# A change to a kernel

A Trainium2 kernel in Tile for eight cores. Each change is traced through the code before it is run; then its result is given, and at the end why.

## The inputs

From the reference program:

~~~python
D_MODEL = 1024
BATCH = 1
SEQ = 256
DEPTH = 2
N_HYB = (DEPTH + 1) // 2
N_REC = DEPTH // 2
NORM_EPS = 1e-6
CONV_K = 4
D_FF = 2816
D_SSM = D_MODEL
SSM_HEAD_DIM = 64
SSM_HEADS = D_SSM // SSM_HEAD_DIM
SSM_GROUPS = 2
SSM_STATE = 128
SSM_CONV_DIM = D_SSM + 2 * SSM_GROUPS * SSM_STATE
SSD_CHUNK = 128
FOX_HEAD_DIM = 128
FOX_HEADS = 8
D_FOX = FOX_HEADS * FOX_HEAD_DIM
Q_BLOCK = 128
HYB_IN = D_SSM + SSM_CONV_DIM + SSM_HEADS + 3 * D_FOX + FOX_HEADS
D_RNN = D_MODEL
RNN_BLOCKS = 8
RNN_BLOCK = D_RNN // RNN_BLOCKS
RG_LRU_C = 8.0
kernel_name = "hybrid_ssd_fox_rglru_macaron_sandwich"
~~~

The reference program's inputs, by name, type and shape, before any split over the cores:

~~~text
x: bfloat16 [1, 256, 1024]
norm_g: bfloat16 [2, 6, 1024]
ffn_w_in: bfloat16 [2, 2, 1024, 5632]
ffn_w_out: bfloat16 [2, 2, 2816, 1024]
hyb_w_in: bfloat16 [1, 1024, 5656]
ssm_conv_w: bfloat16 [1, 4, 1536]
ssm_conv_b: bfloat16 [1, 1536]
ssm_dt_bias: bfloat16 [1, 16]
ssm_a_log: bfloat16 [1, 16]
ssm_d: bfloat16 [1, 16]
ssm_norm_g: bfloat16 [1, 1024]
fox_b_f: bfloat16 [1, 8]
hyb_w_out: bfloat16 [1, 2048, 1024]
rec_w_in: bfloat16 [1, 1024, 2048]
rec_conv_w: bfloat16 [1, 4, 1024]
rec_conv_b: bfloat16 [1, 1024]
rec_w_a: bfloat16 [1, 8, 128, 128]
rec_b_a: bfloat16 [1, 1024]
rec_w_x: bfloat16 [1, 8, 128, 128]
rec_b_x: bfloat16 [1, 1024]
rec_lambda: bfloat16 [1, 1024]
rec_w_out: bfloat16 [1, 1024, 1024]
~~~

## The kernel

This version passes the check below. Parts that the changes do not touch are left out, as marked.

~~~python
import contextlib
import numpy as np
import concourse.bass as bass
from concourse import mybir
BF = mybir.dt.bfloat16
I32 = mybir.dt.int32
F32 = mybir.dt.float32
ALU = mybir.AluOpType
ACT = mybir.ActivationFunctionType
AX = mybir.AxisListType
ALL = ("core_a", "core_b", "hbm")
P = 128
NC = 8
NT = 128
TS = NT // NC
D = 1024
DC = 8
# ... lines 18 to 38 left out
def kernel(tc, ins, outs):
# ... lines 40 to 69 left out
    with (
        tc.sbuf_pool(name="wts", bufs=1) as W,
        tc.sbuf_pool(name="per", bufs=1) as S,
        tc.sbuf_pool(name="wk", bufs=2) as K,
        tc.psum_pool(name="ps", bufs=1) as PS,
    ):
        def st(shape, dt, name):
            return S.tile(shape, dt, name=name)
        one_buf = {"junk", "L1", "M1", "seg", "bc", "vt"}
        shared_tag = {"aa": "zc", "tta": "zz", "d1": "gmk", "ix": "gcx", "uu": "y2", "thr": "L", "x2": "sgx", "x3": "y1",
                      "hr": "ysm", "xc": "sqy", "sw": "lg", "dr": "sqy"}
        def kt(shape, dt, name, bufs=None):
            return K.tile(shape, dt, name=name, tag=shared_tag.get(name, name), bufs=1 if name in one_buf and name not in shared_tag else bufs)
        def mm_t(dt=F32, n=512, tag="mm", bufs=3):
            return PS.tile([P, n], dt, name=tag, tag=tag, bufs=bufs)
        xtok = [st([P, D], BF, f"xtok{h}") for h in range(2)]
        cbt = st([P, 528], BF, "cbt")
        gst = st([96, P], BF, "gst")
        xown = st([2 * TS, D], BF, "xown")
        nc.scalar.preload_act_table_set("natural_log_exp_and_others")
        nc.sync.dma_start(out=xtok[0][:], in_=ins["x"][0, 0:P, :])
# ... lines 91 to 96 stand in the diff
        nc.gpsimd.dma_start(out=pst[60:61, :], in_=ins["ssm_norm_g"][:, :])
        pid_s = nc.sync.partition_id()
        ident = cbt[:, 0:128]
        ones = cbt[:, 128:256]
        maskU = cbt[:, 256:384]
        sel = cbt[:, 384:400]
        win = {}
        wout = {}
        for i in range(2):
            win[i] = W.tile([P, DC, 2, FP], BF, name=f"win{i}")
            nc.vector.memset(win[i][:, :, :, FF:FP], 0.0)
            wout[i] = W.tile([P, 3, D], BF, name=f"wout{i}")
            nc.vector.memset(wout[i][96:128, 2, :], 0.0)
        todo = []
        def queue_load(dst, src, first):
            todo.append((dst, src, first))
        def load_now(n):
            for _ in range(n):
                dst, src, _f = todo.pop(0)()
                nc.sync.dma_start(out=dst, in_=src)
        def load_after(gate, n):
            for _ in range(n):
                dst, src, first = todo.pop(0)()
                nc.gpsimd.tensor_copy(out=first, in_=gate)
                nc.sync.dma_start(out=dst, in_=src)
        def queue_ffn(i):
            l, j = divmod(i, 2)
            src = ins["ffn_w_in"][l, j].rearrange("(c p) f -> p c f", p=P)
            wsrc = ins["ffn_w_out"][l, j]
# ... lines 126 to 131 left out
            def lout(k):
                if k == 0:
                    if i > 1:
                        wout[i] = wout[i - 2]
                o = wout[i]
                if k == 0:
                    return o[:, 0:2, :], wsrc[0:256, :].rearrange("(m p) f -> p m f", p=P), o[0:1, 0, 0:1]
                return o[0:96, 2, :], wsrc[256:352, :], o[0:1, 2, 0:1]
            todo.extend([lambda: lin(0), lambda: lin(1), lambda: lout(0), lambda: lout(1)])
        queue_ffn(0)
# ... lines 142 to 149 stand in the diff
        pstr = st([8, P], BF, "pstr")
        hs = st([P, 2], BF, "hs")
        nc.gpsimd.dma_start(out=hs[:], in_=ins["ssm_a_log"][0].partition_broadcast(P))
        bst = st([3, 1], BF, "bst")
        nc.gpsimd.dma_start(out=bst[0:2, :], in_=ins["ssm_dt_bias"][0].rearrange("(a b) -> a b", b=1))
        nc.gpsimd.dma_start(out=bst[2:3, :], in_=ins["fox_b_f"][0].rearrange("(a b) -> a b", b=1))
        nc.sync.dma_start(out=pstr[0:4, :], in_=ins["rec_conv_w"][0])
        for j, n in enumerate(("rec_conv_b", "rec_b_a", "rec_b_x", "rec_lambda")):
            nc.sync.dma_start(out=pstr[4 + j:5 + j, :], in_=ins[n][:, :])
        dsk = st([P, 1], BF, "dsk")
        for j in range(2):
            nc.gpsimd.dma_start(out=dsk[64 * j:64 * j + 64, :], in_=ins["ssm_d"][0, j:j + 1].partition_broadcast(64))
        cft = st([P, 259], F32, "cft")
        nc.sync.dma_start(out=cft[:], in_=cf_d[:, :])
        negm = cft[:, 0:128]
        gmask = cbt[:, 400:528]
        c3t = st([3, 516], F32, "c3t")
        nc.sync.dma_start(out=c3t[:], in_=c3_d[:, :])
        hw = ins["hyb_w_in"][0].rearrange("(c p) f -> p c f", p=P)
        hwin = W.tile([P, DC, 7, P], BF, name="hwin")
        wdf = W.tile([P, DC, 3], BF, name="wdf")
        nc.sync.dma_start(out=wdf[:, :, 0:2], in_=hw[:, :, bass.ds(pid_s * 2 + 2560, 2)])
        nc.sync.dma_start(out=wdf[:, :, 2:3], in_=hw[:, :, bass.ds(pid_s + 5648, 1)])
        hwout = W.tile([P, 2, D], BF, name="hwout")
        def simple(dst, src, first):
            todo.append(lambda: (dst, src, first))
# ... lines 176 to 180 left out
        for j in range(2):
            simple(hwout[:, j, :], ins["hyb_w_out"][0, bass.ds(pid_s * P + 1024 * j, P), :], hwout[0:1, j, 0:1])
# ... lines 183 to 185 left out
        rsrc = ins["rec_w_in"][0].rearrange("(c p) f -> p c f", p=P)
# ... lines 187 to 189 left out
        simple(rwa[:, 0, :], ins["rec_w_a"][0, 0], rwa[0:1, 0, 0:1])
        simple(rwa[:, 1, :], ins["rec_w_x"][0, 0], rwa[0:1, 1, 0:1])
        rwout = W.tile([P, D], BF, name="rwout")
        simple(rwout[:], ins["rec_w_out"][0], rwout[0:1, 0:1])
        queue_ffn(3)
        release = {
# ... lines 196 to 200 left out
        NS = 6
        snd = [[st([P, D + 2 * s], BF, f"snd{s}_{h}") for h in range(2)] for s in range(2)]
        rcv = [[st([P, D + 2 if s == 1 else D], BF, f"rcv{s}_{h}") for h in range(2)] for s in range(NS)]
        rcvF = [st([P, D], BF, f"rcvF{h}") for h in range(2)]
        agr = [[st([P, NC, P], BF, f"agr{s}_{h}") for h in range(2)] for s in range(NS - 1)]
        fin = [st([P, D], BF, f"fin{h}") for h in range(2)]
        shared = [t[:] for r in rcv for t in r] + [t[:] for r in agr for t in r] + [t[:] for t in fin] + [t[:] for t in rcvF]
        with tc.collective(replica_groups=[list(range(8))], shared_outs=shared, sems=4 * NS + 2) as cc:
            sem_i = [0]
            def exch(dst, src, **pat):
                s = cc.sems[sem_i[0]]
                sem_i[0] += 1
                inc = cc.remote_dma_broadcast_einops(dst, src, remote_sem=s, **pat)
                cc.wait_inc(s, inc, acquire=[dst])
# ... lines 215 to 220 left out
            def lut(**kw):
                with tc.issue_after(phase["ld"].ins) if phase["ld"] else contextlib.nullcontext():
                    phase["ops"].append(nc.scalar.activation(**kw))
            def new_phase(name):
                with contextlib.ExitStack() as stack:
                    for i in phase["ops"][-16:]:
                        stack.enter_context(tc.issue_after(i.ins))
                    phase["ld"] = nc.scalar.preload_act_table_set(name)
                phase["ops"] = []
            def newton_rsqrt(dst, v, y, t):
                hs_ = (slice(0, P // 2), slice(P // 2, P))
                nc.vector.tensor_scalar(out=y[:].bitcast(I32), in0=v[:].bitcast(I32), scalar1=-0.5, scalar2=1597463007.0, op0=ALU.mult, op1=ALU.add)
# ... lines 233 to 239 left out
            def warm(gate, n):
# ... lines 241 to 244 left out
            def gain_setup():
# ... lines 246 to 248 left out
            def gain_half():
                for l in range(2):
                    for j in (1, 5):
                        n = l * 6 + j
                        nc.vector.tensor_scalar(out=gT[:, n, :], in0=gT[:, n, :], scalar1=0.5, scalar2=None, op0=ALU.mult)
# ... lines 254 to 258 left out
            def x0_stat(h):
                junk = snd[0][h]
                ssum = kt([P, 1], F32, "ssum")
                if h == 0:
                    nc.scalar.activation(out=junk[:], in_=xtok[h][:], func=ACT.Square, accum_out=ssum[:])
                else:
                    nc.vector.scalar_tensor_tensor(out=junk[:], in0=xtok[h][:], scalar=1.0, in1=xtok[h][:], op0=ALU.mult, op1=ALU.mult, accum_out=ssum[:])
                r = kt([P, 1], F32, "r0")
                nc.scalar.activation(out=r[:], in_=ssum[:], func=ACT.Ln, scale=1.0 / D, bias=epsc[:])
                nc.scalar.activation(out=r[:], in_=r[:], func=ACT.Exp, scale=-0.5)
                dr = kt([P, P], BF, "dr")
                nc.vector.tensor_scalar(out=dr[:], in0=ident, scalar1=r[:], scalar2=None, op0=ALU.mult)
                x0_dr.append(dr)
            def x0_norm(h):
                dr = x0_dr[h]
                xt = st([P, DC, P], BF, f"xn0_{h}")
                xps = [mm_t(tag="y", bufs=2) for _ in range(2)] if h == 0 else [mm_t(tag=g, bufs=1) for g in ("yr", "ss2")]
                for c in range(DC):
                    nc.tensor.matmul(xps[c // 4][:, (c % 4) * P:(c % 4 + 1) * P], xtok[h][:, c * P:(c + 1) * P], dr[:], start=True, stop=True)
                nc.vector.tensor_tensor(out=xt[:, 0:4, :], in0=xps[0][:].rearrange("p (c t) -> p c t", c=4),
                                        in1=gT[:, 0, 0:4].unsqueeze(2).to_broadcast([P, 4, P]), op=ALU.mult)
                for c in (4, 5):
                    nc.scalar.activation(out=xt[:, c, :], in_=xps[1][:, (c - 4) * P:(c - 3) * P], func=ACT.Copy, scale=gT[:, 0, c:c + 1])
                nc.vector.tensor_tensor(out=xt[:, 6:8, :], in0=xps[1][:, 2 * P:4 * P].rearrange("p (c t) -> p c t", c=2),
                                        in1=gT[:, 0, 6:8].unsqueeze(2).to_broadcast([P, 2, P]), op=ALU.mult)
                xn0.append(xt)
# ... lines 285 to 305 left out
            def send(s, h, ys, copy0=nc.vector.tensor_copy):
                o = snd[s % 2][h]
                e0 = copy0(out=o[:, 0:512], in_=ys[0][:])
                e1 = nc.scalar.copy(out=o[:, 512:1024], in_=ys[1][:])
# ... lines 310 to 312 left out
            def ffn_pre(s, i, h):
                xin = act_in(s, h)
# ... lines 315 to 330 left out
                def silu(m):
                    gs = kt([P, P], F32, "h1", bufs=3)
# ... lines 333 to 377 left out
            def post(s, h, gpost, gnext, gnn):
# ... lines 379 to 389 left out
                yr = PS.tile([P, DC, TS], F32, name="yr", tag="yr", bufs=1)
# ... lines 391 to 423 left out
                if last:
# ... lines 425 to 429 left out
                    ob = snd[0][h][0:TS, :]
                    nc.vector.tensor_copy(out=ob[:, 0:512], in_=tps[0][:])
                    nc.scalar.copy(out=ob[:, 512:1024], in_=tps[1][:])
                    exch(fin[h][:], ob, repeat="R a f -> S (R a) f")
# ... lines 434 to 436 left out
                s2 = PS.tile([P, 3, TS], F32, name="s2", tag="ss2", bufs=1)
                for c in range(DC):
                    nc.tensor.matmul(s2[:].rearrange("p k t -> p (k t)"), ones, k[:, c, :, :].rearrange("p k t -> p (k t)"), start=(c == 0), stop=(c == DC - 1))
# ... lines 440 to 443 left out
                nc.vector.tensor_reduce(out=v2[:], in_=q[:].rearrange("p k t -> p t k"), axis=AX.X, op=ALU.add)
                xn = kt([P, DC, TS], F32, f"xres{h}", bufs=2)
                nc.vector.tensor_tensor(out=xn[:], in0=t[:], in1=x[:], op=ALU.add)
                r2 = kt([P, TS], F32, "r2")
                lut(out=r2[:], in_=v2[:], func=ACT.Ln, scale=1.0 / D, bias=epsc[:])
# ... lines 449 to 452 left out
                lut(out=r2[:], in_=r2[:], func=ACT.Exp, scale=-0.5)
                xb = kt([P, DC, TS], BF, "xb")
                nc.vector.tensor_tensor(out=xb[:], in0=t1[:], in1=r2[:].unsqueeze(1).to_broadcast([P, DC, TS]), op=ALU.mult)
                exch(agr[s][h][:], xb[:].rearrange("p c t -> p (c t)"), repeat="R p f -> S p R f")
                load_after(xb[0:1, 0, 0:1], release.get((s, "g", h), 0))
# ... lines 458 to 463 left out
            Xp = acol = b3 = cbuf = dcol = dgr = dgs = pT = ph = pps = rbuf = cl5 = pR = None
            def mixer_setup():
                nonlocal Xp, cbuf, dgs, pT, pps, rbuf
                pps = PS.tile([P, 16], F32, name="pps", tag="y", bufs=2)
                nc.tensor.matmul(pps[:], pst[:], psel[:], start=True, stop=True)
                pT = st([P, 16], F32, "pT")
                nc.vector.tensor_copy(out=pT[:], in_=pps[:])
                dgs = st([P, 15, P], BF, "dgs")
                for j in range(15):
                    nc.vector.tensor_scalar(out=dgs[:, j, :], in0=ident, scalar1=pT[:, j:j + 1], scalar2=None, op0=ALU.mult)
                cbuf = st([P, 3, 3 + 2 * P], BF, "cbuf")
                nc.vector.memset(cbuf[:, :, 0:3], 0.0)
                rbuf = st([P, 3 + 2 * P], BF, "rbuf")
                nc.vector.memset(rbuf[:, 0:3], 0.0)
                Xp = [st([P, 2, P], BF, f"Xp{h}") for h in range(2)]
                for h in range(2):
                    nc.vector.memset(Xp[h][:], 0.0)
            def mixer_setup2():
                nonlocal acol, b3, dcol
                b3 = st([3, 1], F32, "b3")
                nc.vector.tensor_tensor(out=b3[:], in0=bst[:], in1=c3t[:, 387:388], op=ALU.mult)
                nc.vector.tensor_tensor(out=wdf[:], in0=wdf[:], in1=cft[:, 256:259].unsqueeze(1).to_broadcast([P, DC, 3]), op=ALU.mult)
                acol = st([P, 2], F32, "acol")
                nc.scalar.activation(out=acol[:], in_=hs[:], func=ACT.Exp)
                nc.vector.tensor_scalar(out=acol[:], in0=acol[:], scalar1=-1.0, scalar2=None, op0=ALU.mult)
                dcol = st([P, 1], F32, "dcol")
                nc.vector.tensor_copy(out=dcol[:], in_=dsk[:])
            def rec_setup():
                nonlocal dgr, cl5, pR, ph
                ppr = PS.tile([P, 8], BF, name="ppr", tag="y", bufs=2)
                nc.tensor.transpose(ppr[:], pstr[:], ident[0:8, 0:8])
# ... lines 495 to 499 left out
                for j in range(5):
                    nc.vector.tensor_scalar(out=dgr[:, j, :], in0=ident, scalar1=pR[:, j:j + 1], scalar2=None, op0=ALU.mult)
                lb = st([P, 3], F32, "lb")
                nc.scalar.activation(out=lb[:, 0:1], in_=pR[:, 7:8], func=ACT.Abs)
                nc.scalar.activation(out=lb[:, 0:1], in_=lb[:, 0:1], func=ACT.Exp, scale=-1.0)
                nc.scalar.activation(out=lb[:, 0:1], in_=lb[:, 0:1], func=ACT.Ln, bias=1.0)
                nc.vector.tensor_scalar(out=lb[:, 1:2], in0=pR[:, 7:8], scalar1=-1.0, scalar2=0.0, op0=ALU.mult, op1=ALU.max)
                nc.vector.tensor_tensor(out=lb[:, 2:3], in0=lb[:, 0:1], in1=lb[:, 1:2], op=ALU.add)
                cl5 = st([P, 2], F32, "cl5")
                nc.vector.tensor_scalar(out=cl5[:, 0:1], in0=lb[:, 2:3], scalar1=-4.0, scalar2=None, op0=ALU.mult)
                nc.vector.tensor_scalar(out=cl5[:, 1:2], in0=lb[:, 2:3], scalar1=4.0, scalar2=None, op0=ALU.mult)
            sx = [st([P, 3, P], BF, f"sx{h}") for h in range(2)]
            qk = [st([P, 2, P], BF, f"qk{h}") for h in range(2)]
            vn = [st([P, P], BF, f"vn{h}") for h in range(2)]
            cols = [st([P, 6], F32, f"cols{h}") for h in range(2)]
            last0 = st([P, 3], F32, "last0")
            kb1 = st([P, 2 * P], F32, "kb1")
            kb0 = st([P, P], F32, "kb0")
            sndF = xtok
            sndS = snd[1]
# ... lines 520 to 525 stand in the diff
                def conv(o, j):
# ... lines 527 to 706 stand in the diff
                ps = mm_t()
                def proj(j):
                    for c in range(DC):
                        nc.tensor.matmul(ps[:, j * P:(j + 1) * P], rwin[:, c, j, :], xin(c), start=(c == 0), stop=(c == DC - 1))
                proj(1)
                t0 = h * P
                nc.scalar.copy(out=rbuf[:, 3 + t0:3 + t0 + P], in_=ps[:, P:2 * P])
                yield
                pc = mm_t()
                for k in range(4):
                    nc.tensor.matmul(pc[:, 0:P], dgr[:, k, :], rbuf[:, t0 + k:t0 + k + P], start=(k == 0), stop=False)
                nc.tensor.matmul(pc[:, 0:P], dgr[:, 4, :], ones, start=False, stop=True)
                xc = kt([P, P], BF, "xc")
                nc.scalar.copy(out=xc[:], in_=pc[:, 0:P])
# ... lines 721 to 729 left out
                def gate_in():
                    proj(0)
                    nc.scalar.copy(out=gsb[:], in_=ps[:, 0:P])
                    nc.scalar.activation(out=x2[:], in_=ps[:, 0:P], func=ACT.Square)
                    nc.gpsimd.tensor_scalar(out=x2[:], in0=x2[:], scalar1=0.044715, scalar2=1.0, op0=ALU.mult, op1=ALU.add)
                    nc.gpsimd.tensor_tensor(out=x3[:], in0=x2[:], in1=gsb[:], op=ALU.mult)
                def gates():
                    pg = mm_t()
                    for j in range(2):
                        nc.tensor.matmul(pg[:, j * P:(j + 1) * P], rwa[:, j, :], xc[:], start=True, stop=True)
                    lut(out=th[:, 0, :], in_=pg[:, 0:P], func=ACT.Tanh, scale=0.5, bias=ph[:, 5:6])
                    lut(out=th[:, 1, :], in_=pg[:, P:2 * P], func=ACT.Tanh, scale=0.5, bias=ph[:, 6:7])
                    lut(out=tt[:], in_=th[:, 0, :], func=ACT.Tanh, scale=cl5[:, 1:2], bias=cl5[:, 1:2])
                    lut(out=a[:], in_=th[:, 0, :], func=ACT.Exp, scale=cl5[:, 0:1], bias=cl5[:, 0:1])
                    nc.gpsimd.tensor_scalar(out=ix[:], in0=th[:, 1, :], scalar1=1.0, scalar2=None, op0=ALU.add)
                    nc.gpsimd.tensor_tensor(out=ix[:], in0=ix[:], in1=xc[:], op=ALU.mult)
                    nc.gpsimd.tensor_tensor(out=ix[:], in0=ix[:], in1=tt[:], op=ALU.mult)
                if h == 0:
# ... lines 748 to 750 left out
                    lut(out=tg[:], in_=x3[:], func=ACT.Tanh, scale=float(np.sqrt(2.0 / np.pi)))
                    yield
                else:
# ... lines 754 to 757 left out
                    lut(out=tg[:], in_=x3[:], func=ACT.Tanh, scale=float(np.sqrt(2.0 / np.pi)))
                d1 = kt([P, P], F32, "d1")
                nc.vector.scalar_tensor_tensor(out=d1[:], in0=tt[:], scalar=1.0, in1=tt[:], op0=ALU.add, op1=ALU.mult)
# ... lines 761 to 767 left out
                nc.gpsimd.tensor_scalar(out=tg[:], in0=tg[:], scalar1=1.0, scalar2=None, op0=ALU.add)
                nc.gpsimd.tensor_tensor(out=g2[:], in0=tg[:], in1=gsb[:], op=ALU.mult)
                nc.vector.tensor_tensor_scan(out=hsc[h][:], data0=a[:], data1=uu[:], initial=(0.0 if h == 0 else hsc[0][:, P - 1:P]), op0=ALU.mult, op1=ALU.add)
                hr = kt([P, P], BF, "hr")
                nc.vector.scalar_tensor_tensor(out=hr[:], in0=hsc[h][:], scalar=float(0.25 * np.sqrt(2.0)), in1=g2[:], op0=ALU.mult, op1=ALU.mult)
                yield
                ys = [mm_t(tag="y", bufs=2) for _ in range(2)]
                for n in range(2):
                    nc.tensor.matmul(ys[n][:], hr[:], rwout[:, n * 512:(n + 1) * 512], start=True, stop=True)
                send(s, h, ys, nc.vector.tensor_copy if h else nc.scalar.copy)
                yield
            gains = [((0, 1), (0, 2)), ((0, 3), (0, 4)), ((0, 5), (1, 0)), ((1, 1), (1, 2)), ((1, 3), (1, 4)), ((1, 5), None)]
            def post_gen(s, h):
                gp, gn = gains[s]
                return post(s, h, gp, gn, gains[s + 1][1] if s + 1 < len(gains) else None)
            def pre_gen(s, h):
                if s == 1:
                    return hyb_pre(s, h)
                if s == 4:
                    return rec_pre(s, h)
# ... lines 788 to 794 stand in the diff
            def low(fn):
                def go():
                    with tc.high_priority(offset=-250):
                        fn()
                return go
            def after_send(fn):
                def go():
                    with contextlib.ExitStack() as stack:
                        for i in pin:
                            stack.enter_context(tc.issue_after(i.ins))
                        fn()
# ... lines 806 to 817 stand in the diff
                ffn + "B*3 w2 a b*3 w2 b",
            ]
            manual = mybir.EngineType.DVE, mybir.EngineType.Activation, mybir.EngineType.Pool
            with tc.manual_schedule(engines={mybir.EngineType.PE}):
                prev = None
                for s in range(6):
                    streams = {"A": pre_gen(s, 0), "B": pre_gen(s, 1), "a": post_gen(s, 0), "b": post_gen(s, 1), "z": prev}
# ... lines 825 to 829 stand in the diff
~~~

## The check

Each version is built for the chip and then run in the instruction-level simulator with its race detector on. The run must end, and the outputs must be finite and agree with the reference within bounds. A version can fail by a data race, a semaphore race, a deadlock, NaN or inf, wrong values, a read of memory that it has not written, or a refusal by the build. The simulator fills memory that was never written with NaN and refuses most reads of bytes that still belong to an earlier tile. Tile gives a tile its slot at its first write; tiles of one tag take their slots in the order in which the code first writes them, while other ready work may be reordered; a deadlock over slots is found when the kernel is built.

## Change 1, to the kernel above

~~~diff
--- before.py
+++ after.py
@@ -91,6 +91,8 @@
         nc.sync.dma_start(out=cbt[:], in_=cb_d[:, :])
         nc.sync.dma_start(out=gst[:], in_=ins["norm_g"].rearrange("l j (c d) -> (l j c) d", d=P))
         pst = st([61, P], BF, "pst")
+        nc.sync.dma_start(out=pst[0:48, :], in_=ins["ssm_conv_w"][0].rearrange("k (j p) -> (k j) p", p=P))
+        nc.sync.dma_start(out=pst[48:60, :], in_=ins["ssm_conv_b"][0].rearrange("(j p) -> j p", p=P))
         pid_g = nc.gpsimd.partition_id()
         psel = st([61, 16], BF, "psel")
         nc.gpsimd.dma_start(out=psel[:], in_=sel_d[bass.ds(pid_g, 1)].rearrange("g r n -> (g r) n"))
@@ -142,8 +144,6 @@
         load_now(2)
         nc.sync.dma_start(out=xtok[1][:], in_=ins["x"][0, P:2 * P, :])
         load_now(2)
-        nc.sync.dma_start(out=pst[0:48, :], in_=ins["ssm_conv_w"][0].rearrange("k (j p) -> (k j) p", p=P))
-        nc.sync.dma_start(out=pst[48:60, :], in_=ins["ssm_conv_b"][0].rearrange("(j p) -> j p", p=P))
         for h in range(2):
             nc.sync.dma_start(out=xown[h * TS:(h + 1) * TS, :], in_=ins["x"][0, bass.ds(pid_s * TS + h * P, TS), :])
         grp = pid_s // 4
@@ -520,6 +520,16 @@
             def hyb_pre(s, h):
                 xin = act_in(s, h)
                 t0 = h * P
+                nk = (h + 1) * P
+                cl = cols[h]
+                kb = kb1 if h else kb0
+                T = {}
+                def tmp(name, shape, dt=F32, **kw):
+                    T[name] = kt(shape, dt, name, **kw)
+                    return T[name]
+                def ptile(key, tag, shape=(P, 512), dt=F32):
+                    T[key] = PS.tile(list(shape), dt, name=key, tag=tag, bufs={"mm": 3, "y": 2}.get(tag, 1))
+                    return T[key]
                 def proj(o, j):
                     for c in range(DC):
                         nc.tensor.matmul(o, hwin[:, c, j, :], xin(c), start=(c == 0), stop=(c == DC - 1))
@@ -527,180 +537,179 @@
                     for k in range(4):
                         nc.tensor.matmul(o, dgs[:, 4 * j + k, :], cbuf[:, j, t0 + k:t0 + k + P], start=(k == 0), stop=False)
                     nc.tensor.matmul(o, dgs[:, 12 + j, :], ones, start=False, stop=True)
-                p1 = mm_t()
-                for j in (1, 2):
-                    proj(p1[:, j * P:(j + 1) * P], j)
-                    if j == 1:
-                        yield
-                nc.scalar.copy(out=cbuf[:, 1:3, 3 + t0:3 + t0 + P], in_=p1[:, P:3 * P].rearrange("p (j t) -> p j t", j=2))
-                yield
-                p1x = PS.tile([P, P], F32, name="p1x", tag="y", bufs=2)
-                proj(p1x[:], 0)
-                nc.vector.tensor_copy(out=cbuf[:, 0, 3 + t0:3 + t0 + P], in_=p1x[:])
-                load_after(cbuf[0:1, 0, 3 + t0:4 + t0], release.get((s, "x", h), 0))
-                yield
-                pd = PS.tile([3, P], F32, name="pd", tag="y", bufs=2)
-                for c in range(DC):
-                    nc.tensor.matmul(pd[:], wdf[:, c, :], xin(c), start=(c == 0), stop=(c == DC - 1))
-                dtx = kt([3, P], F32, "dtx")
-                nc.scalar.activation(out=dtx[:], in_=pd[:], func=ACT.Identity, bias=b3[:])
-                ab = kt([3, P], F32, "ab")
-                lut(out=ab[:], in_=dtx[:], func=ACT.Abs)
-                mx0 = kt([3, P], F32, "mx0")
-                nc.vector.tensor_scalar(out=mx0[:], in0=dtx[:], scalar1=0.0, scalar2=None, op0=ALU.max)
-                yield
-                p2 = mm_t()
-                proj(p2[:, 0:P], 4)
-                proj(p2[:, P:2 * P], 5)
-                lut(out=ab[:], in_=ab[:], func=ACT.Exp, scale=-1.0)
-                lut(out=ab[:], in_=ab[:], func=ACT.Ln, bias=1.0)
-                nc.vector.tensor_copy(out=qk[h][:].rearrange("p j t -> p (j t)"), in_=p2[:, 0:2 * P])
-                dt3 = kt([3, P], F32, "dt3")
-                nc.vector.tensor_tensor(out=dt3[:], in0=mx0[:], in1=ab[:], op=ALU.add)
-                yield
-                pcb = mm_t()
-                for j in range(3):
-                    conv(pcb[:, j * P:(j + 1) * P], j)
-                gcb = kt([P, 3 * P], F32, "gcb", bufs=1)
-                sgb = kt([P, 3 * P], F32, "sgb", bufs=1)
-                cum3 = kt([3, P], F32, "cum3")
-                nc.vector.tensor_scalar(out=gcb[:], in0=pcb[:, 0:3 * P], scalar1=-43.0, scalar2=None, op0=ALU.max)
-                nc.vector.tensor_tensor_scan(out=cum3[:], data0=c3t[:, 388:516], data1=dt3[:], initial=0.0, op0=ALU.mult, op1=ALU.add)
-                yield
-                lut(out=sgb[:], in_=gcb[:], func=ACT.Exp, scale=-1.0)
-                p3 = mm_t()
-                proj(p3[:, 0:P], 6)
-                proj(p3[:, P:2 * P], 3)
-                vt = kt([P, P], BF, "vt")
-                zc = kt([P, P], F32, "zc")
-                zz = kt([P, P], F32, "zz")
-                lut(out=sgb[:], in_=sgb[:], func=ACT.Ln, bias=1.0)
-                nc.scalar.copy(out=vt[:], in_=p3[:, 0:P])
-                nc.vector.tensor_scalar(out=zc[:], in0=p3[:, P:2 * P], scalar1=-43.0, scalar2=None, op0=ALU.max)
-                lut(out=sgb[:], in_=sgb[:], func=ACT.Exp, scale=-1.0)
-                lut(out=zz[:], in_=zc[:], func=ACT.Exp, scale=-1.0)
-                nc.vector.tensor_tensor(out=sx[h][:, 1:3, :].rearrange("p j t -> p (j t)"), in0=sgb[:, P:3 * P], in1=gcb[:, P:3 * P], op=ALU.mult)
-                nc.gpsimd.tensor_tensor(out=sx[h][:, 0, :], in0=sgb[:, 0:P], in1=gcb[:, 0:P], op=ALU.mult)
-                yield
-                pcum = mm_t()
-                for j in range(3):
-                    nc.tensor.matmul(pcum[:, j * P:(j + 1) * P], c3t[:, j * P:(j + 1) * P], cum3[:], start=True, stop=True)
-                pcol = PS.tile([P, 6], F32, name="pcol", tag="y", bufs=2)
-                nc.tensor.matmul(pcol[:, 0:3], cum3[:], c3t[:, 384:387], start=True, stop=True)
-                nc.tensor.matmul(pcol[:, 3:6], dt3[:], c3t[:, 384:387], start=True, stop=True)
-                cl = cols[h]
-                nk = (h + 1) * P
-                kb = kb1 if h else kb0
-                lut(out=zz[:], in_=zz[:], func=ACT.Ln, bias=1.0)
-                nc.scalar.copy(out=cl[:], in_=pcol[:])
-                if h == 0:
-                    nc.scalar.copy(out=kb1[:, 0:P], in_=pcum[:, 2 * P:3 * P])
-                else:
-                    bc = kt([P, 2], F32, "bc")
-                    nc.vector.tensor_tensor(out=bc[:], in0=last0[:, 0:2], in1=cols[0][:, 0:2], op=ALU.subtract)
-                    nc.vector.tensor_tensor(out=bc[:], in0=bc[:], in1=acol[:], op=ALU.mult)
-                seg = kt([P, 2, P], F32, "seg")
-                for j in range(2):
-                    nc.vector.tensor_scalar(out=seg[:, j, :], in0=pcum[:, j * P:(j + 1) * P], scalar1=cl[:, j:j + 1], scalar2=0.0, op0=ALU.subtract, op1=ALU.max)
-                lut(out=zz[:], in_=zz[:], func=ACT.Exp, scale=-1.0)
-                L = kt([P, 2, P], F32, "L")
-                for j in range(2):
-                    lut(out=L[:, j, :], in_=seg[:, j, :], func=ACT.Exp, scale=acol[:, j:j + 1])
-                if h == 0:
-                    nc.vector.tensor_tensor(out=kb[:, 0:P], in0=pcum[:, 2 * P:3 * P], in1=negm, op=ALU.add)
-                    nc.vector.tensor_copy(out=last0[:], in_=pcum[:].rearrange("p (j t) -> p j t", t=P)[:, 0:3, P - 1])
-                else:
-                    nc.vector.scalar_tensor_tensor(out=kb[:, P:2 * P], in0=pcum[:, 2 * P:3 * P], scalar=last0[:, 2:3], in1=negm, op0=ALU.add, op1=ALU.add)
-                    L1 = kt([P, 2, P], F32, "L1")
+                def f_B():
+                    proj(ptile("p1", "mm")[:, P:2 * P], 1)
+                def f_C():
+                    proj(T["p1"][:, 2 * P:3 * P], 2)
+                    nc.scalar.copy(out=cbuf[:, 1:3, 3 + t0:3 + t0 + P], in_=T["p1"][:, P:3 * P].rearrange("p (j t) -> p j t", j=2))
+                def f_x():
+                    p1x = ptile("p1x", "y", (P, P))
+                    proj(p1x[:], 0)
+                    nc.vector.tensor_copy(out=cbuf[:, 0, 3 + t0:3 + t0 + P], in_=p1x[:])
+                def f_pd():
+                    pd = ptile("pd", "y", (3, P))
+                    for c in range(DC):
+                        nc.tensor.matmul(pd[:], wdf[:, c, :], xin(c), start=(c == 0), stop=(c == DC - 1))
+                    dtx, ab, mx0 = tmp("dtx", [3, P]), tmp("ab", [3, P]), tmp("mx0", [3, P])
+                    nc.scalar.activation(out=dtx[:], in_=pd[:], func=ACT.Identity, bias=b3[:])
+                    lut(out=ab[:], in_=dtx[:], func=ACT.Abs)
+                    nc.vector.tensor_scalar(out=mx0[:], in0=dtx[:], scalar1=0.0, scalar2=None, op0=ALU.max)
+                def f_dt():
+                    ab = T["ab"]
+                    lut(out=ab[:], in_=ab[:], func=ACT.Exp, scale=-1.0)
+                    lut(out=ab[:], in_=ab[:], func=ACT.Ln, bias=1.0)
+                def f_cs():
+                    dt3, cum3 = tmp("dt3", [3, P]), tmp("cum3", [3, P])
+                    nc.vector.tensor_tensor(out=dt3[:], in0=T["mx0"][:], in1=T["ab"][:], op=ALU.add)
+                    nc.vector.tensor_tensor_scan(out=cum3[:], data0=c3t[:, 388:516], data1=dt3[:], initial=0.0, op0=ALU.mult, op1=ALU.add)
+                def f_q():
+                    proj(ptile("p2", "mm")[:, 0:P], 4)
+                def f_k():
+                    proj(T["p2"][:, P:2 * P], 5)
+                    nc.vector.tensor_copy(out=qk[h][:].rearrange("p j t -> p (j t)"), in_=T["p2"][:, 0:2 * P])
+                def f_conv():
+                    pcb = ptile("pcb", "mm")
+                    for j in range(3):
+                        conv(pcb[:, j * P:(j + 1) * P], j)
+                    gcb = tmp("gcb", [P, 3 * P], bufs=1)
+                    tmp("sgb", [P, 3 * P], bufs=1)
+                    nc.vector.tensor_scalar(out=gcb[:], in0=pcb[:, 0:3 * P], scalar1=-43.0, scalar2=None, op0=ALU.max)
+                def f_e1():
+                    lut(out=T["sgb"][:], in_=T["gcb"][:], func=ACT.Exp, scale=-1.0)
+                def f_e2():
+                    lut(out=T["sgb"][:], in_=T["sgb"][:], func=ACT.Ln, bias=1.0)
+                def f_e3():
+                    lut(out=T["sgb"][:], in_=T["sgb"][:], func=ACT.Exp, scale=-1.0)
+                def f_cum():
+                    pcum, pcol = ptile("pcum", "mm"), ptile("pcol", "y", (P, 6))
+                    cum3 = T["cum3"]
+                    nc.tensor.matmul(pcol[:, 0:3], cum3[:], c3t[:, 384:387], start=True, stop=True)
+                    nc.tensor.matmul(pcol[:, 3:6], T["dt3"][:], c3t[:, 384:387], start=True, stop=True)
+                    for j in range(3):
+                        nc.tensor.matmul(pcum[:, j * P:(j + 1) * P], c3t[:, j * P:(j + 1) * P], cum3[:], start=True, stop=True)
+                    nc.scalar.copy(out=cl[:], in_=pcol[:])
+                def f_kb():
+                    pcum = T["pcum"]
+                    if h == 0:
+                        nc.vector.tensor_tensor(out=kb[:, 0:P], in0=pcum[:, 2 * P:3 * P], in1=negm, op=ALU.add)
+                        nc.vector.tensor_copy(out=last0[:], in_=pcum[:].rearrange("p (j t) -> p j t", t=P)[:, 0:3, P - 1])
+                        nc.scalar.copy(out=kb1[:, 0:P], in_=pcum[:, 2 * P:3 * P])
+                    else:
+                        nc.vector.scalar_tensor_tensor(out=kb[:, P:2 * P], in0=pcum[:, 2 * P:3 * P], scalar=last0[:, 2:3], in1=negm, op0=ALU.add, op1=ALU.add)
+                def f_seg():
+                    if h == 1:
+                        bc = tmp("bc", [P, 2])
+                        nc.vector.tensor_tensor(out=bc[:], in0=last0[:, 0:2], in1=cols[0][:, 0:2], op=ALU.subtract)
+                        nc.vector.tensor_tensor(out=bc[:], in0=bc[:], in1=acol[:], op=ALU.mult)
+                    seg = tmp("seg", [P, 2, P])
                     for j in range(2):
-                        lut(out=L1[:, j, :], in_=pcum[:, j * P:(j + 1) * P], func=ACT.Exp, scale=acol[:, j:j + 1], bias=bc[:, j:j + 1])
-                nc.gpsimd.tensor_tensor(out=zz[:], in0=zz[:], in1=zc[:], op=ALU.mult)
-                nc.gpsimd.tensor_scalar(out=zc[:], in0=zz[:], scalar1=pT[:, 15:16], scalar2=None, op0=ALU.mult)
-                yield
-                pS = mm_t()
-                for b in range(h + 1):
-                    nc.tensor.matmul(pS[:, b * P:(b + 1) * P], qk[h][:, 0, :], qk[b][:, 1, :], start=True, stop=True)
-                pv = PS.tile([P, P], BF, name="pv", tag="y", bufs=2)
-                nc.tensor.transpose(pv[:], vt[:], ident)
-                nc.scalar.copy(out=vn[h][:], in_=pv[:])
-                lg = kt([P, 2, P], F32, "lg")[:].rearrange("p b t -> p (b t)")
-                nc.vector.scalar_tensor_tensor(out=lg[:, 0:nk], in0=pS[:, 0:nk], scalar=float(128 ** -0.5), in1=kb[:, 0:nk], op0=ALU.mult, op1=ALU.add)
-                yield
-                pg = mm_t()
-                for b in range(h + 1):
-                    nc.tensor.matmul(pg[:, b * P:(b + 1) * P], sx[b][:, 1, :], sx[h][:, 2, :], start=True, stop=True)
-                px = PS.tile([P, P], BF, name="px", tag="y", bufs=2)
-                nc.tensor.transpose(px[:], sx[h][:, 0, :], ident)
-                for j in range(2):
-                    nc.scalar.activation(out=Xp[h][:, j, 64 * j:64 * j + 64], in_=px[:, 64 * j:64 * j + 64], func=ACT.Copy, scale=cl[:, 3 + j:4 + j])
-                gmk = kt([P, P], F32, "gmk")
-                nc.vector.tensor_tensor(out=gmk[:], in0=pg[:, h * P:(h + 1) * P], in1=maskU, op=ALU.mult)
-                mx = kt([P, 1], F32, "mx")
-                nc.vector.tensor_reduce(out=mx[:], in_=lg[:, 0:nk], axis=AX.X, op=ALU.max, negate=True)
-                pe = kt([P, 2 * P], F32, "pe")
-                rs = kt([P, 1], F32, "rs")
-                lut(out=pe[:, 0:nk], in_=lg[:, 0:nk], func=ACT.Exp, bias=mx[:], accum_out=rs[:])
-                M = kt([P, 2, P], BF, "M")
-                nc.vector.tensor_tensor(out=M[:], in0=L[:], in1=gmk[:].unsqueeze(1).to_broadcast([P, 2, P]), op=ALU.mult)
-                Ms = []
-                if h == 1:
-                    M1 = kt([P, 2, P], BF, "M1")
-                    nc.vector.tensor_tensor(out=M1[:], in0=L1[:], in1=pg[:, 0:P].unsqueeze(1).to_broadcast([P, 2, P]), op=ALU.mult)
-                    Ms.append((0, M1))
-                Ms.append((h, M))
-                ri = kt([P, 1], F32, "ri")
-                nc.vector.reciprocal(out=ri[:], in_=rs[:])
-                pn = kt([P, 2 * P], BF, "pn")
-                nc.vector.tensor_scalar(out=pn[:, 0:nk], in0=pe[:, 0:nk], scalar1=ri[:], scalar2=None, op0=ALU.mult)
-                yield
-                py = PS.tile([P, P], F32, name="py", tag="y", bufs=2)
-                n = 0
-                for b, m in Ms:
+                        nc.vector.tensor_scalar(out=seg[:, j, :], in0=T["pcum"][:, j * P:(j + 1) * P], scalar1=cl[:, j:j + 1], scalar2=0.0, op0=ALU.subtract, op1=ALU.max)
+                def f_L():
+                    L = tmp("L", [P, 2, P])
                     for j in range(2):
-                        nc.tensor.matmul(py[:], Xp[b][:, j, :], m[:, j, :], start=(n == 0), stop=(n == 2 * len(Ms) - 1))
-                        n += 1
-                y1 = kt([P, P], F32, "y1")
-                nc.vector.scalar_tensor_tensor(out=y1[:], in0=sx[h][:, 0, :], scalar=dcol[:], in1=py[:], op0=ALU.mult, op1=ALU.add)
-                yield
-                pt = PS.tile([P, 2 * P], BF, name="pt", tag="y", bufs=2)
-                for b in range(h + 1):
-                    nc.tensor.transpose(pt[:, b * P:(b + 1) * P], pn[:, b * P:(b + 1) * P], ident)
-                pts = kt([P, 2 * P], BF, "pts")
-                nc.vector.tensor_copy(out=pts[:, 0:nk], in_=pt[:, 0:nk])
-                ysm = kt([P, P], BF, "ysm")
-                nc.vector.tensor_tensor(out=ysm[:], in0=y1[:], in1=zc[:], op=ALU.mult)
-                y2 = kt([P, P], F32, "y2")
-                nc.vector.tensor_tensor(out=y2[:], in0=y1[:], in1=zz[:], op=ALU.mult)
-                sqy = kt([P, P], BF, "sqy")
-                nc.scalar.activation(out=sqy[:], in_=y2[:], func=ACT.Square)
-                yield
-                po = PS.tile([P, P], F32, name="po", tag="y", bufs=2)
-                for b in range(h + 1):
-                    nc.tensor.matmul(po[:], vn[b][:], pts[:, b * P:(b + 1) * P], start=(b == 0), stop=(b == h))
-                ob = kt([P, P], BF, "obh")
-                nc.scalar.copy(out=ob[:], in_=po[:])
-                yield
-                pr = PS.tile([P, 1], F32, name="pr", tag="ss", bufs=1)
-                ysS = [mm_t(tag="y", bufs=2) for _ in range(2)]
-                for n in range(2):
-                    nc.tensor.matmul(ysS[n][:], ysm[:], hwout[:, 0, n * 512:(n + 1) * 512], start=True, stop=True)
-                nc.tensor.matmul(pr[:], sqy[:], ones[:, 0:1], start=True, stop=True)
-                o = sndS[h]
-                nc.vector.tensor_copy(out=o[:, D:D + 1], in_=pr[:])
-                nc.scalar.copy(out=o[:, 512:1024], in_=ysS[1][:])
-                nc.vector.tensor_copy(out=o[:, 0:512], in_=ysS[0][:])
-                nc.vector.tensor_tensor(out=o[:, D + 1:D + 2], in0=pr[:], in1=o[:, D:D + 1], op=ALU.subtract)
-                exch(rcv[s][h][:], o[:], rearrange="R (S a) f -> S (R a) f")
-                yield
-                ysF = [mm_t(tag="y", bufs=2) for _ in range(2)]
-                for n in range(2):
-                    nc.tensor.matmul(ysF[n][:], ob[:], hwout[:, 1, n * 512:(n + 1) * 512], start=True, stop=True)
-                oF = sndF[h]
-                nc.vector.tensor_copy(out=oF[:, 0:512], in_=ysF[0][:])
-                nc.scalar.copy(out=oF[:, 512:1024], in_=ysF[1][:])
-                exch(rcvF[h][:], oF[:], rearrange="R (S a) f -> S (R a) f")
-                load_after(oF[0:1, 0:1], release.get((s, "a", h), 0))
-                yield
+                        lut(out=L[:, j, :], in_=T["seg"][:, j, :], func=ACT.Exp, scale=acol[:, j:j + 1])
+                def f_L1():
+                    L1 = tmp("L1", [P, 2, P])
+                    for j in range(2):
+                        lut(out=L1[:, j, :], in_=T["pcum"][:, j * P:(j + 1) * P], func=ACT.Exp, scale=acol[:, j:j + 1], bias=T["bc"][:, j:j + 1])
+                def f_v():
+                    proj(ptile("p3", "y")[:, 0:P], 6)
+                    nc.scalar.copy(out=tmp("vt", [P, P], BF)[:], in_=T["p3"][:, 0:P])
+                def f_z():
+                    proj(T["p3"][:, P:2 * P], 3)
+                    nc.vector.tensor_scalar(out=tmp("zc", [P, P])[:], in0=T["p3"][:, P:2 * P], scalar1=-43.0, scalar2=None, op0=ALU.max)
+                def f_z1():
+                    lut(out=tmp("zz", [P, P])[:], in_=T["zc"][:], func=ACT.Exp, scale=-1.0)
+                def f_z2():
+                    lut(out=T["zz"][:], in_=T["zz"][:], func=ACT.Ln, bias=1.0)
+                def f_z3():
+                    zz = T["zz"]
+                    lut(out=zz[:], in_=zz[:], func=ACT.Exp, scale=-1.0)
+                    nc.gpsimd.tensor_tensor(out=zz[:], in0=zz[:], in1=T["zc"][:], op=ALU.mult)
+                def f_pv():
+                    pv = ptile("pv", "y", (P, P), BF)
+                    nc.tensor.transpose(pv[:], T["vt"][:], ident)
+                    nc.scalar.copy(out=vn[h][:], in_=pv[:])
+                def f_sx():
+                    sgb, gcb = T["sgb"], T["gcb"]
+                    nc.gpsimd.tensor_tensor(out=sx[h][:, 0, :], in0=sgb[:, 0:P], in1=gcb[:, 0:P], op=ALU.mult)
+                    nc.vector.tensor_tensor(out=sx[h][:, 1:3, :].rearrange("p j t -> p (j t)"), in0=sgb[:, P:3 * P], in1=gcb[:, P:3 * P], op=ALU.mult)
+                def f_S():
+                    pS = ptile("pS", "mm")
+                    for b in range(h + 1):
+                        nc.tensor.matmul(pS[:, b * P:(b + 1) * P], qk[h][:, 0, :], qk[b][:, 1, :], start=True, stop=True)
+                    lg = tmp("lg", [P, 2, P])[:].rearrange("p b t -> p (b t)")
+                    nc.vector.scalar_tensor_tensor(out=lg[:, 0:nk], in0=pS[:, 0:nk], scalar=float(128 ** -0.5), in1=kb[:, 0:nk], op0=ALU.mult, op1=ALU.add)
+                    nc.vector.tensor_reduce(out=tmp("mx", [P, 1])[:], in_=lg[:, 0:nk], axis=AX.X, op=ALU.max, negate=True)
+                def f_pe():
+                    pe, rs = tmp("pe", [P, 2 * P]), tmp("rs", [P, 1])
+                    lg = T["lg"][:].rearrange("p b t -> p (b t)")
+                    lut(out=pe[:, 0:nk], in_=lg[:, 0:nk], func=ACT.Exp, bias=T["mx"][:], accum_out=rs[:])
+                def f_pn():
+                    ri, pn = tmp("ri", [P, 1]), tmp("pn", [P, 2 * P], BF)
+                    nc.vector.reciprocal(out=ri[:], in_=T["rs"][:])
+                    nc.vector.tensor_scalar(out=pn[:, 0:nk], in0=T["pe"][:, 0:nk], scalar1=ri[:], scalar2=None, op0=ALU.mult)
+                def f_G():
+                    pg = ptile("pg", "mm")
+                    for b in range(h + 1):
+                        nc.tensor.matmul(pg[:, b * P:(b + 1) * P], sx[b][:, 1, :], sx[h][:, 2, :], start=True, stop=True)
+                    nc.vector.tensor_tensor(out=tmp("gmk", [P, P])[:], in0=pg[:, h * P:(h + 1) * P], in1=maskU, op=ALU.mult)
+                def f_px():
+                    px = ptile("px", "y", (P, P), BF)
+                    nc.tensor.transpose(px[:], sx[h][:, 0, :], ident)
+                    for j in range(2):
+                        nc.scalar.activation(out=Xp[h][:, j, 64 * j:64 * j + 64], in_=px[:, 64 * j:64 * j + 64], func=ACT.Copy, scale=cl[:, 3 + j:4 + j])
+                def f_M():
+                    nc.vector.tensor_tensor(out=tmp("M", [P, 2, P], BF)[:], in0=T["L"][:], in1=T["gmk"][:].unsqueeze(1).to_broadcast([P, 2, P]), op=ALU.mult)
+                def f_M1():
+                    nc.vector.tensor_tensor(out=tmp("M1", [P, 2, P], BF)[:], in0=T["L1"][:], in1=T["pg"][:, 0:P].unsqueeze(1).to_broadcast([P, 2, P]), op=ALU.mult)
+                def f_pt():
+                    pt = ptile("pt", "y", (P, 2 * P), BF)
+                    for b in range(h + 1):
+                        nc.tensor.transpose(pt[:, b * P:(b + 1) * P], T["pn"][:, b * P:(b + 1) * P], ident)
+                    nc.vector.tensor_copy(out=tmp("pts", [P, 2 * P], BF)[:, 0:nk], in_=pt[:, 0:nk])
+                def f_po():
+                    po = ptile("po", "y", (P, P))
+                    for b in range(h + 1):
+                        nc.tensor.matmul(po[:], vn[b][:], T["pts"][:, b * P:(b + 1) * P], start=(b == 0), stop=(b == h))
+                    nc.scalar.copy(out=tmp("obh", [P, P], BF)[:], in_=po[:])
+                def f_py():
+                    py = ptile("py", "y", (P, P))
+                    Ms = [(h, "M")] + ([(0, "M1")] if h else [])
+                    for b, m in Ms:
+                        for j in range(2):
+                            nc.tensor.matmul(py[:], Xp[b][:, j, :], T[m][:, j, :], start=(b == h and j == 0), stop=(m == Ms[-1][1] and j == 1))
+                    nc.vector.scalar_tensor_tensor(out=tmp("y1", [P, P])[:], in0=sx[h][:, 0, :], scalar=dcol[:], in1=py[:], op0=ALU.mult, op1=ALU.add)
+                def f_ysm():
+                    nc.vector.scalar_tensor_tensor(out=tmp("ysm", [P, P], BF)[:], in0=T["y1"][:], scalar=pT[:, 15:16], in1=T["zz"][:], op0=ALU.mult, op1=ALU.mult)
+                    nc.vector.tensor_tensor(out=tmp("y2", [P, P])[:], in0=T["y1"][:], in1=T["zz"][:], op=ALU.mult)
+                def f_sqy():
+                    nc.scalar.activation(out=tmp("sqy", [P, P], BF)[:], in_=T["y2"][:], func=ACT.Square)
+                def f_oF():
+                    ysF = [mm_t(), mm_t()] if h else [mm_t(tag=g, bufs=1) for g in ("yr", "ss2")]
+                    for n in range(2):
+                        nc.tensor.matmul(ysF[n][:], T["obh"][:], hwout[:, 1, n * 512:(n + 1) * 512], start=True, stop=True)
+                    oF = sndF[h]
+                    nc.vector.tensor_copy(out=oF[:, 0:512], in_=ysF[0][:])
+                    nc.scalar.copy(out=oF[:, 512:1024], in_=ysF[1][:])
+                    exch(rcvF[h][:], oF[:], rearrange="R (S a) f -> S (R a) f")
+                    if h == 0:
+                        load_after(oF[0:1, 0:1], release.get((s, "a", h), 0))
+                def f_oS():
+                    pr = ptile("pr", "ss", (P, 1))
+                    ysS = [mm_t(tag="y", bufs=2) for _ in range(2)]
+                    for n in range(2):
+                        nc.tensor.matmul(ysS[n][:], T["ysm"][:], hwout[:, 0, n * 512:(n + 1) * 512], start=True, stop=True)
+                    nc.tensor.matmul(pr[:], T["sqy"][:], ones[:, 0:1], start=True, stop=True)
+                    o = sndS[h]
+                    nc.vector.tensor_copy(out=o[:, D:D + 1], in_=pr[:])
+                    nc.scalar.copy(out=o[:, 512:1024], in_=ysS[1][:])
+                    nc.vector.tensor_copy(out=o[:, 0:512], in_=ysS[0][:])
+                    nc.vector.tensor_tensor(out=o[:, D + 1:D + 2], in0=pr[:], in1=o[:, D:D + 1], op=ALU.subtract)
+                    exch(rcv[s][h][:], o[:], rearrange="R (S a) f -> S (R a) f")
+                    if h == 1:
+                        load_after(o[0:1, 0:1], release.get((s, "a", h), 0))
+                return {k[2:]: f for k, f in locals().items() if k.startswith("f_")}
             hsc = [st([P, P], F32, f"hsc{h}") for h in range(2)]
             def rec_pre(s, h):
                 xin = act_in(s, h)
@@ -788,7 +797,9 @@
                 return ffn_pre(s, {0: 0, 2: 1, 3: 2, 5: 3}[s], h)
             def run(order, streams):
                 for t in " ".join(" ".join([t.split("*")[0]] * int(t.split("*")[1])) if "*" in t else t for t in order.split()).split():
-                    if t in calls:
+                    if "." in t:
+                        streams[t[0]][t[2:]]()
+                    elif t in calls:
                         calls[t]()
                     else:
                         next(streams[t])
@@ -806,12 +817,14 @@
                 return go
             calls = {"par2": after_send(mixer_setup2), "rec": low(rec_setup), "set0": lambda: new_phase("exp_and_others"), "set6": lambda: new_phase("natural_log_exp_and_others"), "own": after_send(own_setup), "w": lambda: warm(cbt[:, 0:128].unsqueeze(1).to_broadcast([P, 4, P]), 6),
                      "w2": lambda: warm(cbt[:, 0:128].unsqueeze(1).to_broadcast([P, 4, P]), 2),
-                     "gs": gain_setup, "x0A": lambda: (x0_stat(0), x0_norm(0), gain_half()), "sB": lambda: x0_stat(1), "x0B": lambda: x0_norm(1), "par": after_send(mixer_setup),
+                     "gs": gain_setup, "x0A": lambda: (x0_stat(0), x0_norm(0), gain_half()), "sB": lambda: x0_stat(1), "x0B": lambda: x0_norm(1), "par": low(mixer_setup),
                      "warm": lambda: warm(cbt[:, 0:128].unsqueeze(1).to_broadcast([P, 4, P]), 3)}
             ffn = "A z A z A z A A z A z A z A z A z A*2 B*5 a B B a B a "
             orders = [
-                "gs warm x0A w2 A*3 sB A*5 x0B A*3 own B*5 a B B a B a B a a B a par2 a*2 B w2 par",
-                "A z A z A z z A z z A z z A*3 B*2 A*2 B*3 A*2 B A*3 B*4 a a B a B a B a a B a B a a b w2",
+                "gs warm x0A w2 A*3 par sB A*5 x0B A*3 own B*5 a B B a B a B a a B a par2 a*2 B w2",
+                "A.B z A.pd z z A.C A.dt A.x z A.cs A.q z z A.conv z A.e1 A.k z A.v A.e2 A.cum A.z A.e3 A.kb A.z1 A.seg A.sx A.z2 A.L A.S A.z3 A.G A.px A.M A.pe A.pn A.pv "
+                "B.B B.pd A.py A.ysm B.C A.pt A.sqy B.dt A.po B.x A.oS B.q B.cs A.oF B.conv B.e1 B.k a B.cum B.S a B.e2 B.v a B.z a B.e3 B.kb a B.sx B.seg a B.z1 a B.L a B.z2 B.G a "
+                "B.z3 B.px B.M B.L1 B.M1 B.pe B.pn B.pv B.py B.ysm B.pt B.po B.sqy B.oS B.oF b w2",
                 ffn + "B a*2 B a*2 B a rec warm",
                 ffn + "B a*2 B a*2 B a warm",
                 "A z A z z A z*4 set0 A z A w B*4 A B set6 a B a*7 w warm",
@@ -825,5 +838,5 @@
                     with tc.manual_schedule(engines=set(manual)) if s > 0 else contextlib.nullcontext():
                         run(orders[s], streams)
                     prev = streams["b"]
-                    for k in "AB" + ("ab" if s == 5 else "a"):
+                    for k in ("" if s == 1 else "AB") + ("ab" if s == 5 else "a"):
                         assert next(streams[k], "end") == "end", (s, k)
~~~

### Trace

1. The diff, hunk by hunk.
   - Hunk 1 and hunk 2: the two `nc.sync` loads into `pst[0:48]` and `pst[48:60]` move earlier, directly after `pst` is created.
   - Hunk 3: `hyb_pre` gains `nk`, `cl`, `kb`, the dict `T`, and the helpers `tmp` and `ptile` (PSUM tags mm 3, y 2, others 1).
   - Hunk 4: the generator body becomes functions `f_*` returned in a dict. `p3` moves to tag y. The first half's `ysF` uses "yr" and "ss2", the second half's uses mm. `zc` times `pT` folds into `f_ysm`. The "x" `load_after` goes, and the "a" one is split between `f_oF` (h=0) and `f_oS` (h=1).
   - Hunk 5: `run` handles tokens that contain a dot.
   - Hunk 6: `par` becomes `low(mixer_setup)` inside order 0, and order 1 is rewritten token by token.
   - Hunk 7: for s=1 the exhaustion assertion drops A and B.

2. `pst` loads. The destination rows 0:48, 48:60 and 60:61 are disjoint and cover all 61 partitions. The reader is `nc.tensor.matmul(pps[:], pst[:], psel[:], ...)`, which now runs in order 0. All three writes are created before it, so Tile's tracked dependencies order them. This closes.

3. Earlier `par`. `pps` takes tag y after the two `xps` tiles of `x0_norm(0)`, whose readers come earlier in the program. The tiles `pT`, `dgs`, `cbuf`, `rbuf` and `Xp` are set through `nonlocal`. `conv` and `f_ysm` look up `dgs`, `cbuf` and `pT` when called, in order 1. The memsets of `cbuf[:, :, 0:3]` and `Xp` also come earlier in the program than their uses. The low priority delays them but removes no dependency.

4. Dispatch. For the token "A.B", `t[0]` is "A" and `t[2:]` is "B". The outermost iterable of the comprehension, `locals().items()`, is evaluated in the scope of `hyb_pre`, so it finds the `f_` functions. No `yield` remains in `hyb_pre`, so it returns the dict at once, and hunk 7 matches that. `act_in` now runs when `streams` is built rather than at the first step; its lines are left out.

5. Stream counts. The old order 1 has 8 z, 9 a and 1 b. In the new one z follows A.B (1), A.pd (3), A.x (4), A.q (6), A.conv (7) and A.k (8). a follows B.k, B.S, B.v, B.z, B.kb, B.seg, B.z1, B.L and B.G, which is 9, and b is 1. The counts agree, so the assertion on "a" still meets an ended generator.

6. Prefetches. Does dropping the "x" release leave weights unloaded? That depends on the entries of `release`, whose lines are left out. No verdict rests on it.

7. Gain algebra. Formerly `zc = zz*pT` and `ysm = y1*zc`. Now `f_ysm` computes `(y1*pT)*zz` with a [P,1] scalar. The product is the same up to rounding. `y2 = y1*zz` is unchanged.

8. PSUM reuse. In A, `p3` on y is live from A.v to A.z, while A.cum takes the other y slot for `pcol`, which a ScalarE copy empties inside `f_cum`. Two y slots are enough for these two. `ysF` of the first half takes "yr" and "ss2" after all eight z steps and before the first a. `pcum` of B stays live on mm until `f_L1`; `pS` and `pg` take the other two of the three. Whether the a steps take mm in that stretch lies partly in left-out lines, and no cycle shows in the printed ones.

9. Data order for A. The sequence cum, z, e3, kb, z1, seg, sx, z2, L, S follows the needs. `f_kb` writes `kb0[:, 0:P]`, and also `last0` and `kb1[:, 0:P]`. `f_S` with nk=128 then reads `kb0[:, 0:128]`. After that, px and M precede py; pn precedes pt; pv and pt precede po; ysm and sqy precede oS. Every A read has an earlier writer.

10. Data order for B. Here h=1, nk=(1+1)*128=256 and kb=`kb1`, which has shape [128, 256]. The tokens run "B.cum B.S a B.e2 B.v a B.z a B.e3 B.kb a". `f_S` reads `in1=kb[:, 0:nk]`, so columns 0 to 255 of `kb1`. Who has written columns 128 to 255 by then? There are two writers in the printed code. `nc.scalar.copy(out=kb1[:, 0:P], ...)` in A.kb covers columns 0 to 127. `nc.vector.scalar_tensor_tensor(out=kb[:, P:2 * P], ...)` covers the rest, but it belongs to B.kb, five B tokens after B.S.

11. Could reordering rescue that read? Both instructions are VectorE instructions, and order 1 runs under `tc.manual_schedule(engines=set(manual))` with DVE in the set, so the code's order holds. Even without that, Tile tracks the earlier read against the later write as write-after-read, which keeps the read first. `kb1` comes from `st`, a bufs=1 pool with one tile per name, and `hyb_pre` runs only at s=1, so no earlier trip filled these columns. The old body wrote `kb[:, P:2 * P]` before its `lg` instruction; the new order breaks that.

12. Consequence. The simulator holds NaN in those bytes. `lg[:, 128:256] = pS*128^-0.5 + NaN` is NaN on every partition. The same function's `tensor_reduce` then reads all 256 columns into `mx`. After that `f_pe` uses `mx` as bias and `rs` collects the sum, so `pn`, `pts`, `obh` and the second half's exchanged tile are NaN as well. Nothing orders wrongly in the race sense: Tile sees the accesses and orders them.

13. Other B needs, briefly. B.seg reads `last0` and `cols[0]`, both written in A. B.L1 needs `bc` from B.seg, which is earlier. B.M1 follows L1 and G. B.z3 follows z2. B.sx follows e3 and conv. The `gcb`, `sgb`, `seg` and `vt` single slots have their A readers before the B writers. Only B.S is out of place.

14. Weighing. The read in step 10 is certain on every schedule and is not conditional on hidden lines. The hidden `release` entries and the mm slots during the a steps are only possibilities. The fault is a read of never-written columns, and the simulator's NaN fill should expose it as a NaN in `lg` at B.S, well before any output comparison. The forecast is a failure by NaN on the way, with the unwritten-read label as the close alternative.

Verdict before the run: it produces NaN or inf (chance of passing: 4 in 100).

### Result

The version read memory that it had not written, or went out of bounds.

~~~text
concourse.bass_interp.WorkerFailure: Worker process crashed during simulation: 1 (exit code 1), 7 (exit code 1)
Worker 1 raised RuntimeError: Attempt to read data for sbuf tensor kb1_215 (id: 72) accessed memory that's partially uninitialized
(The other workers' errors are in this exception's `raised`, and on stderr.)
~~~

## Trying a fix

Step 10 found it: the message's `kb1` (`kb1_215`) is partly unwritten when `B.S` reads all 256 columns, because `B.kb`, which fills columns 128 to 255, comes later. A repair must put `B.kb` before `B.S`; directly after `B.cum` its `pcum` exists.

~~~diff
--- before.py
+++ after.py
@@ -824,5 +824,5 @@
                 "gs warm x0A w2 A*3 par sB A*5 x0B A*3 own B*5 a B B a B a B a a B a par2 a*2 B w2",
                 "A.B z A.pd z z A.C A.dt A.x z A.cs A.q z z A.conv z A.e1 A.k z A.v A.e2 A.cum A.z A.e3 A.kb A.z1 A.seg A.sx A.z2 A.L A.S A.z3 A.G A.px A.M A.pe A.pn A.pv "
-                "B.B B.pd A.py A.ysm B.C A.pt A.sqy B.dt A.po B.x A.oS B.q B.cs A.oF B.conv B.e1 B.k a B.cum B.S a B.e2 B.v a B.z a B.e3 B.kb a B.sx B.seg a B.z1 a B.L a B.z2 B.G a "
+                "B.B B.pd A.py A.ysm B.C A.pt A.sqy B.dt A.po B.x A.oS B.q B.cs A.oF B.conv B.e1 B.k a B.cum B.kb B.S a B.e2 B.v a B.z a B.e3 a B.sx B.seg a B.z1 a B.L a B.z2 B.G a "
                 "B.z3 B.px B.M B.L1 B.M1 B.pe B.pn B.pv B.py B.ysm B.pt B.po B.sqy B.oS B.oF b w2",
                 ffn + "B a*2 B a*2 B a rec warm",
~~~

With `B.kb` between `B.cum` and `B.S`, both halves of `kb1` are written before `lg` reads them; `last0` comes from `A.kb`. The nine `a` steps stay, and `pcum` still lives until `B.L1`, so no slot is held longer. The first fault may have hidden another: the dropped "x" release could leave loads queued if left-out entries use it. Every other printed token has its writers earlier, so a pass is expected. Chance of passing: 86 in 100.

The patched version passed the check.

The run confirms that with `B.kb` directly after `B.cum` the read in `f_S` is covered, and no second fault showed behind it; the patched version was not run on a chip. The patch cures the fault by moving one token. It adds no wait beyond the needed one, keeps the nine `a` steps and gives up no part of the change. The dropped "x" release did no harm in this run, but no run tested that removal alone.

## Why change 1 failed

The check can fail a version for a read of memory which it has not written, and the message shows that the simulator stopped at such a read. Tile orders a read and a write of the same bytes by the order in which the code creates them, so a write created after a read of its bytes cannot be placed ahead of it. In the old body one generator step wrote `kb[:, P:2 * P]` and a later step computed `lg`, so no order string could swap them.

The result on a chip would be harmed too: in the logits' second 128 columns the scaled `pS` would have whatever those bytes held added to it, instead of the sum of `pcum`, `last0` and `negm`. This follows from the code's order; not run.

The trace in hindsight. Steps 10 and 11 decided it and hold. The failure that was predicted first did not come.

Step 12 is false where it says "`lg[:, 128:256] = pS*128^-0.5 + NaN` is NaN on every partition" and lets NaN spread to `pn`, `pts` and `obh`. The read itself was refused, so the simulator never got as far as that value.

Step 14 is false in "The forecast is a failure by NaN on the way" and in "should expose it as a NaN in `lg` at B.S". So is the verdict's "it produces NaN or inf". The run ended on the unwritten read, which step 14 had named only as the close alternative.

Steps 4 (`act_in`), 6 (`release`) and 8 (mm during the a steps) touched left-out lines. The patched version keeps those parts and passed, so none of them makes the check fail.

To carry over. When a generator's body is split into named steps and reordered by a token string, list for each step and each half the column ranges it reads, and check that every range's writer comes earlier in the program, whether earlier in the string or in setup code that runs before it. If the range is unwritten, expect the simulator to refuse a VectorE read like the one in `f_S` before any NaN spreads.
